# A change to a kernel

A Trainium2 kernel in raw Bass. Each change is traced through the code before it is run; then its result is given, and at the end why.

## The inputs

From the reference program:

~~~python
D_MODEL = 1024
BATCH = 1
SEQ = 256
DEPTH = 2
N_A = DEPTH // 2
N_B = DEPTH - N_A
HEAD_DIM = 64
MIX_WIDTH = D_MODEL
MEM_HEADS = 4
MEM_WIDTH = MEM_HEADS * HEAD_DIM
MEM_LEN = 256
CONV_CH = MIX_WIDTH - MEM_WIDTH
CONV_K = 3
NSA_HEADS = CONV_CH // HEAD_DIM
NSA_KV_GROUPS = 2
NSA_HPG = NSA_HEADS // NSA_KV_GROUPS
N_BRANCH = 3
NSA_Q_WIDTH = NSA_HEADS * HEAD_DIM
NSA_GATE_WIDTH = NSA_HEADS * N_BRANCH
CMP_LEN = 32
CMP_STRIDE = 16
CMP_HIDDEN = 256
SEL_BLOCK = 64
SEL_TOPK = 16
N_LOCAL_SEL = 2
WINDOW = 512
Q_BLOCK = 128
REL_BUCKETS = 32
REL_MAX_DIST = 1024
FF_DIM = 4 * D_MODEL
EPS = 1e-6
NEG = -1e30
FORCE_SCORE = 1e4
DEPTH_2 = 1
CHUNK = 64
NORM_EPS = 1e-6
RWKV_HEAD = 64
RWKV_WIDTH = D_MODEL
RWKV_HEADS = RWKV_WIDTH // RWKV_HEAD
DECAY_LORA = 64
AAA_LORA = 64
GATE_LORA = 128
RWKV_GN_EPS = 64e-5
RWKV_SPLITS = (RWKV_WIDTH, 2 * RWKV_WIDTH, 3 * RWKV_WIDTH, 3 * RWKV_WIDTH + DECAY_LORA, 3 * RWKV_WIDTH + DECAY_LORA + AAA_LORA)
SSD_WIDTH = 2 * D_MODEL
def setup_inputs(seed=0):
    out = dict(first_inputs(seed))
    for name, value in second_inputs(seed + 1).items():
        if name != "x":
            out[name + "_2"] = value
    return out
def setup_inputs(seed=0):
    import zlib
    import numpy as np
    out = dict(_drawn_inputs(seed))
    spreads = {}
    factors = {'b_q_gain': 5.214,
     'k_gain': 3.906,
     'mem_norm': 4.303,
     'mem_q_gain': 8.0,
     'mem_k_gain': 4.683,
     'b_gate_2': 3.558,
     'rwkv_w_decay_2': 4.713,
     'rwkv_k_k_2': 8.729,
     'rwkv_ln_g_2': 5.847,
     'rwkv_ln_b_2': 8.0,
     'ssd_norm_g_2': 3.428,
     'b_router_group_2': 38.469,
     'b_router_expert_2': 42.945,
     'cmp_pos': 2.811,
     'rwkv_r_k_2': 4.353,
     'ffn_norm_g_2': 4.361}
    for name, (base, spread) in spreads.items():
        noise = np.random.default_rng([zlib.crc32(name.encode()), seed]).standard_normal(out[name].shape)
        drawn = base * np.exp(spread * noise) if base else spread * noise
        out[name] = jnp.asarray(drawn.astype(out[name].dtype))
    for name, factor in factors.items():
        out[name] = (out[name] * factor).astype(out[name].dtype)
    return out
~~~

## The kernel

This version passes the check below. Parts that the changes do not touch are left out, as marked.

~~~python
from contextlib import ExitStack, contextmanager
import numpy as np
import concourse.bass as bass
from concourse import mybir
F32 = mybir.dt.float32
F32R = mybir.dt.float32r
BF16 = mybir.dt.bfloat16
I32 = mybir.dt.int32
ALU = mybir.AluOpType
ACT = mybir.ActivationFunctionType
AX = mybir.AxisListType
P = 128
S = 256
NT = S // P
D = 1024
KD = D // P
HD = 64
NEG = -1e30
EPS = 1e-6
CONV_CH = 768
NH = CONV_CH // HD
G = 2
HPG = NH // G
MW = 256
# ... lines 25 to 28 left out
CMP_L, CMP_S = 32, 16
# ... lines 30 to 33 left out
RC = RW // P
LORA = 64
CT = 64
CH = S // CT
R_COLS = 3 * RW + 2 * LORA + P
SW = 2048
SH = SW // HD
SG = 4
# ... lines 42 to 46 left out
RING = 4
SLOTS = 64
FAR = 1024.0
UC = 512
def bucket_of(dist):
    n = np.maximum(dist, 0)
    nf = np.maximum(n, 1).astype(np.float32)
    large = 16 + (np.log(nf / np.float32(16)) / np.float32(np.log(64.0)) * np.float32(16)).astype(np.int32)
    return np.where(n < 16, n, np.minimum(large, 31))
def constants():
    i = np.arange(P)
    parts = {}
    parts["ident"] = np.eye(P)
    parts["strict_incl"] = np.concatenate([i[:, None] < i[None, :], i[:, None] <= i[None, :]], 1)
    level = []
    i = np.arange(P) % CT
# ... lines 63 to 66 left out
    parts["levels"] = np.concatenate(level, 1)
    parts["strict64"] = np.concatenate([i[:, None] < i[None, 0:CT], i[:, None] <= i[None, 0:CT]], 1)
    parts["ident64"] = i[:, None] == i[None, 0:CT]
    parts["restart"] = np.broadcast_to(np.arange(S) % CT > 0, (P, S))
    i = np.arange(P)
    y = np.arange(512) - 255
    hot = np.zeros((P, 512))
    hot[np.where(y >= 0, bucket_of(y), NBK), np.arange(512)] = 1
    parts["hot"] = hot
    parts["headsel"] = np.arange(2)[None, :] == (i // HD)[:, None]
    parts["cmp_rows"] = (i[:, None] + P * np.arange(NT)[None, :]) >= CMP_L - 1
# ... lines 78 to 83 stand in the diff
    for k, v in parts.items():
        at[k] = (n, n + v.shape[1])
        n += v.shape[1]
    return np.concatenate([np.asarray(v, np.float32) for v in parts.values()], 1), at
class Chain:
    def __init__(self, eng, sem):
        self.eng, self.sem, self.n = eng, sem, 0
    def __call__(self, ins):
        self.n += 1
        ins.then_inc(self.sem, 1)
        self.eng.wait_ge(self.sem, self.n)
# ... lines 95 to 99 left out
class Stream:
    def __init__(self, slots, sems):
        self.slots, self.sems = slots, sems
        self.src = []
        self.need = {}
        self.done = {}
# ... lines 106 to 108 left out
        for n, src in enumerate(self.src):
# ... lines 110 to 113 left out
        _, kc, cols = self.src[n]
# ... lines 115 to 118 left out
    def load(self, sp, n):
        src, kc, cols = self.src[n]
        before = [u for u in range(n - RING, -1, -RING) if self.src[u] is not None][:1]
        if before and before[0] in self.done:
            sp.wait_ge(*self.done[before[0]])
# ... lines 124 to 129 left out
def program(nc, a, out, at, dumps=()):
    with ExitStack() as ctx:
        seen = {}
        def sb(name, shape, dt=F32, on=None):
            seen[name] = seen.get(name, 0) + 1
            name = name if seen[name] == 1 else f"{name}_{seen[name]}"
            return (on or ctx).enter_context(nc.sbuf_tensor(name, shape, dt))
        used, cooling = [], []
        def sem(name):
            used.append(nc.alloc_semaphore(name=f"{name}_{len(seen)}_{len(used)}"))
            return used[-1]
# ... lines 141 to 153 left out
        ps = ctx.enter_context(nc.psum_tensor("ps", [P, 8, 512], F32))
# ... lines 155 to 159 left out
        def c_(name):
            lo, hi = at[name]
            return const[:, lo:hi]
        ident = c_("ident")
        def dump(name, t):
            if name in dumps:
                dd = nc.dram_tensor("dump_" + name, list(t.shape), F32, kind="ExternalOutput").ap()
                ds = sem("dump")
                with meeting() as block:
                    @block.sync
                    def _(sp):
                        sp.dma_start(dd, t[tuple(slice(None) for _ in t.shape)]).then_inc(ds, 16)
                        sp.wait_ge(ds, 16)
# ... lines 173 to 222 left out
        def stage(name, n_jobs, produce, consume, on_vector=lambda j: j % 2 == 0, uses=(), loads=()):
            full, free_v, free_a = sem(name + "_full"), sem(name + "_free_v"), sem(name + "_free_a")
# ... lines 225 to 231 left out
                def _(pe):
                    for j in range(n_jobs):
                        if j >= n_banks:
                            b = j - n_banks
                            pe.wait_ge(free_v if on_vector(b) else free_a, nth[b])
                        produce(pe, j, bank(j)).then_inc(full, 1)
                    for u, j in dict(uses).items():
                        stream.done[u] = (full, j + 1)
                @block.vector
                def _(dve):
                    chain = Chain(dve, chain_v)
                    for j in range(n_jobs):
                        if on_vector(j):
                            dve.wait_ge(full, j + 1)
                            consume(dve, j, bank(j), chain, True).then_inc(free_v, 1)
                @block.scalar
                def _(act):
                    chain = Chain(act, chain_a)
                    for j in range(n_jobs):
                        if not on_vector(j):
                            act.wait_ge(full, j + 1)
                            consume(act, j, bank(j), chain, False).then_inc(free_a, 1)
                @block.sync
                def _(sp):
                    for dst, src in loads:
                        sp.dma_start(dst, src).then_inc(loaded, 16)
                    if uses:
                        stream.prefetch(sp, max(dict(uses)) + 1)
                    if loads:
                        sp.wait_ge(loaded, 16 * len(loads))
        def split_stage(name, units, consume, src, pair=None, depth=3, on_vector=lambda j: j % 2 == 0, loads=(),
                        act_then=None, dve_then=None):
            full, used, free_v, free_a = (sem(f"{name}_{s}") for s in ("full", "used", "free_v", "free_a"))
# ... lines 265 to 275 left out
            for _, _, products in units:
                n_used += 1
                whole[1].append((used, n_used))
                done = [p[0] for p in products if p[6]]
# ... lines 280 to 395 left out
                    def _(sp):
                        for dst, source in loads:
                            sp.dma_start(dst, source).then_inc(loaded, 16)
                        for n, (u, _, _) in enumerate(units):
                            stream.done[u] = (w_lo, 2 * (n + 1) + 1)
                        stream.prefetch(sp, units[-1][0] + 1)
                        if loads:
                            sp.wait_ge(loaded, 16 * len(loads))
# ... lines 404 to 411 left out
        def feature_chunk(pe, u, c0, width, dst, src=None):
# ... lines 413 to 416 left out
        def token_tile(pe, u, c0, width, t, dst, src=None, first=True, last=True):
# ... lines 418 to 455 left out
        for name, _, n in gain_rows:
# ... lines 457 to 475 left out
                def _(sp):
                    sp.wait_ge(x_landed, 16)
                    sp.wait_ge(bias_out, 16)
        def setup(mem, rows, table, hb):
            landed = sem("setup_landed")
            turned, taken, cleared = sem("setup_turned"), sem("setup_taken"), sem("setup_cleared")
            n = 0
            with meeting() as block:
                n_rows = len(row_list)
# ... lines 485 to 488 left out
                def _(pool):
                    pool.memset(rows[:, :, :], 0.0).then_inc(cleared, 1)
                    pool.wait_ge(cleared, 1)
                    for tile, r, k, src in on_pool:
                        pool.dma_start(rows[r:r + k, tile, :], src).then_inc(rows_landed, 16)
                    pool.wait_ge(taken, 1)
                    pool.dma_start(dist_row, hb[0:NH, :]).then_inc(bias_out, 16)
                @block.sync
                def _(sp):
                    for dst, src in [(mem[:, :, :], a["mem"][0].rearrange("(t p) d -> p t d", p=P)),
                                     (const[:, :], a["const"])]:
                        sp.dma_start(dst, src).then_inc(landed, 16)
                    sp.wait_ge(cleared, 1)
                    for tile, r, k, src in on_sp:
                        sp.dma_start(rows[r:r + k, tile, :], src).then_inc(landed, 16)
# ... lines 504 to 508 left out
                def _(act):
                    nonlocal n
                    for name, v, k in gain_rows:
                        lo = g_at[name][0]
                        act.dma_start(gains[:, lo:lo + k], everywhere(v, k)).then_inc(landed, 16)
                        n += 1
                    for i, v in enumerate((a["ssd_dt_bias_2"], a["ssd_a_log_2"])):
                        act.dma_start(ssd_cols[:, i:i + 1], bass.AP(v.tensor, v.offset, [[1, SH], [1, 1]]))\
                            .then_inc(landed, 16)
                        n += 1
                    act.dma_start(cmp2[:, :, :, :], a["cmp_w2"].rearrange("i (k p) d -> p i k d", p=P))\
                        .then_inc(landed, 16)
                    act.wait_ge(cleared, 2)
                    act.dma_start(table[0:NBK, :], a["rel_bias"]).then_inc(landed, 16)
                    n += 2
                @block.tensor
                def _(pe):
                    pe.wait_ge(cleared, 2)
                    pe.wait_ge(landed, 16 * n)
                    pe.wait_ge(rows_landed, 16 * len(on_pool))
                    pe.matmul(ps[0:NH, 3, :], table[0:NBK + 1, :], c_("hot")[0:NBK + 1, :],
                              start=True, stop=True).then_inc(turned, 1)
                    for i in range(3):
                        pe.transpose(ps[:, i, 0:P], rows[:, i, :], ident).then_inc(turned, 1)
                @block.vector
                def _(dve):
                    dve.wait_ge(cleared, 1)
                    dve.memset(table[:, :], NEG).then_inc(cleared, 1)
                    dve.wait_ge(turned, 1)
                    dve.tensor_copy(hb[0:NH, :], ps[0:NH, 3, :]).then_inc(taken, 1)
                    dve.wait_ge(turned, 4)
                    for i in range(3):
# ... lines 541 to 560 stand in the diff
                            for gname, g0, (hi, lo) in in_parts:
                                act.activation(hi[:, c, :], ps[:, c, 0:S], ACT.Copy, scale=col(gname, g0 + c))\
                                    .then_inc(led, 1)
                            if c % 2:
                                for gname, g0, dst in plain:
# ... lines 566 to 582 stand in the diff
                                for gname, g0, dst in plain:
                                    dve.tensor_scalar(dst[:, c, :], ps[:, c, 0:S], col(gname, g0 + c), None, ALU.mult)
                            for n, (gname, g0, (hi, lo)) in enumerate(in_parts):
                                dve.wait_ge(led, c * len(in_parts) + n + 1)
                                dve.scalar_tensor_tensor(lo[:, c, :], ps[:, c, 0:S], col(gname, g0 + c),
# ... lines 588 to 635 stand in the diff
            with ExitStack() as on:
                kv = sb("mem_kv", [P, 2, NT, 2 * MW], on=on)
                kn = sb("mem_kn", [P, 2, NT, MW], on=on)
                sq = sb("mem_sq", [P, 2, NT, MW], on=on)
                st = sb("mem_st", [P, 2, 2, NT, MH], on=on)
                def produce(pe, j, bank):
# ... lines 642 to 650 left out
                head_norm("mem_k", [([heads(kn[:, l])], heads(kv[:, l, :, 0:MW]), heads(sq[:, l]), st[:, l],
                                     gain("mem_k_gain", l * HD), 1.0) for l in range(2)],
                          copies=[(mem_v[:, l], kv[:, l, :, MW:]) for l in range(2)])
                def turn(pe, j, bank):
                    layer, pair = divmod(j, MW // P)
                    for t in range(NT):
                        mm = pe.transpose(bank[:, t * P:(t + 1) * P], kn[:, layer, t, pair * P:(pair + 1) * P], ident)
# ... lines 658 to 660 left out
        def attention(name, items, cat, cT=None):
            n = len(items)
            scored, added, topped, exped, scaled, turned, taken, given, emptied, chain_sem = \
                (sem(f"{name}_{s}") for s in ("scored", "added", "topped", "exped", "scaled", "turned", "taken",
# ... lines 665 to 671 left out
            with ExitStack() as on:
# ... lines 673 to 675 left out
                sums = sb(name + "_sums", [P, 2, 2 * NH], on=on)
# ... lines 677 to 692 left out
                with meeting() as block:
                    @block.tensor
                    def _(pe):
                        def scores(i):
                            it = items[i]
                            if i >= 2:
                                if items[i - 2]["kind"] == "mem":
                                    pe.wait_ge(exped, i - 1)
                                else:
                                    pe.wait_ge(added, added_after[i - 1])
# ... lines 703 to 705 left out
                        def turn(i):
                            it = items[i]
                            pe.wait_ge(scaled, i + 1)
# ... lines 709 to 717 left out
                            mm.then_inc(turned, 1)
# ... lines 719 to 738 left out
                    def _(dve):
# ... lines 740 to 773 left out
                        def scale(i):
# ... lines 775 to 809 left out
                    def _(act):
                        def exps(i):
# ... lines 812 to 820 left out
                            for s in range(2 * it["per"]):
# ... lines 822 to 826 left out
                                last = act.activation(packed(i)[:, lo:lo + it["keys"]], src, ACT.Exp,
                                                      bias=segments(top, i)[:, s:s + 1],
                                                      accum_out=segments(sums, i)[:, s:s + 1])
# ... lines 830 to 852 left out
        def add_projection(name, u0, src):
            def consume(eng, j, bank, chain, vector):
                half, t = divmod(j, NT)
# ... lines 856 to 858 left out
        def turn_into(name, src, chunks, dst, dst0=0, scale=None):
# ... lines 860 to 870 left out
        def turn_into_pair(name, src, chunks, pair, scale=None):
            turned, led, left = sem(name + "_turned"), sem(name + "_hi"), sem(name + "_lo")
            with meeting() as block:
                @block.tensor
                def _(pe):
                    for c in range(chunks):
                        if c >= 8:
                            pe.wait_ge(left, c - 7)
                        for t in range(NT):
                            mm = pe.transpose(ps[:, c % 8, t * P:(t + 1) * P], src[:, t, c * P:(c + 1) * P], ident)
                        mm.then_inc(turned, 1)
                @block.scalar
                def _(act):
                    for c in range(chunks):
                        act.wait_ge(turned, c + 1)
                        act.activation(pair[0][:, c, :], ps[:, c % 8, 0:S], ACT.Copy, scale=scale(c) if scale else 1.0)\
                            .then_inc(led, 1)
                @block.vector
                def _(dve):
                    for c in range(chunks):
                        dve.wait_ge(led, c + 1)
                        dve.scalar_tensor_tensor(pair[1][:, c, :], ps[:, c % 8, 0:S], scale(c) if scale else 1.0,
                                                 pair[0][:, c, :].bitcast(F32), ALU.mult, ALU.subtract)\
                            .then_inc(left, 1)
# ... lines 895 to 898 left out
        def mlp(layer, h_pair):
# ... lines 900 to 908 left out
            ups, rect, squared, hid_hi, hid_lo, downs, closed, w_hi, w_lo = \
# ... lines 910 to 913 left out
            with ExitStack() as on:
# ... lines 915 to 925 left out
                with meeting() as block:
# ... lines 927 to 957 left out
                    def _(act):
# ... lines 959 to 967 left out
                        def turn(i, b, last=False):
                            for m in range(nb):
                                done = i * (body * nb) + (b * nb + m + 1)
# ... lines 971 to 988 left out
                    def _(dve):
# ... lines 990 to 994 left out
                        def turn(i, b, last=False):
                            for m in range(nb):
                                done = i * (body * nb) + (b * nb + m + 1)
# ... lines 998 to 1069 left out
        def memory_queries(layer, q, qT):
            with ExitStack() as on:
                qn = sb("mq_n", [P, NT, MW], on=on)
                sq = sb("mq_sq", [P, NT, MW], on=on)
# ... lines 1074 to 1097 left out
        def shared_kv(sh, hkv):
            with ExitStack() as on2:
# ... lines 1100 to 1125 left out
                half = CMP_S // 2
                with meeting() as block:
                    @block.vector
                    def _(dve):
                        for i in range(2):
                            for g in range(G):
                                for part in range(2):
                                    src = pair[:, i, g, part * CMP_S:part * CMP_S + NC * CMP_S]\
                                        .rearrange("p (c l two) -> p l c two", c=NC, two=2)[:, :, :, 0]
                                    pos = col("cmp_pos", i * CMP_L // 2 + part * half, half)
                                    dve.tensor_tensor(flat[:, i, part * half:(part + 1) * half, g * NC:(g + 1) * NC],
                                                      src, pos.unsqueeze(2).broadcast_to([P, half, NC]), ALU.add)
# ... lines 1138 to 1175 left out
                sq = sb("kn_sq", [P, 3, NT, G, HD], on=on2)
# ... lines 1177 to 1323 left out
                    def _(pe):
                        for n in range(CH):
                            for c in range(RC):
                                for hp in range(2):
                                    mm = pe.matmul(ps[rows(hp), n, c * CT:(c + 1) * CT], y_of[rows(hp), n, c, :],
                                                   c_("ident64")[rows(hp), :], start=True, stop=True)
                            mm.then_inc(turned, 1)
                    @block.scalar
                    def _(act):
                        for n in range(CH):
                            act.wait_ge(turned, n + 1)
                            act.activation(pair[0][:, :, n * CT:(n + 1) * CT],
                                           ps[:, n].rearrange("p (c s) -> p c s", c=RC), ACT.Copy).then_inc(led, 1)
                    @block.vector
                    def _(dve):
                        for n in range(CH):
                            dve.wait_ge(led, n + 1)
                            part = slice(n * CT, (n + 1) * CT)
                            dve.tensor_tensor(pair[1][:, :, part], ps[:, n].rearrange("p (c s) -> p c s", c=RC),
                                              pair[0][:, :, part].bitcast(F32), ALU.subtract)
                project("up_rwkv", unit["up_rwkv"], None, by_a, pair=pair)
        def rwkv_prepare(on, lora, r, k, w_da, qr, bh, kh, kk, carry):
# ... lines 1346 to 1355 left out
            half = RC // 2
# ... lines 1357 to 1454 left out
                def _(pool):
                    chain = Chain(pool, chain_p)
                    chain(pool.tensor_scalar(keep[:, :], col("k_a", 0, RC), -1.0, 1.0, ALU.mult, ALU.add))
                    for c in range(RC):
                        pool.wait_ge(up_out, 2 * c + 2)
                        last = pool.tensor_scalar(kh[:, c, :], aa[:, c, :], col("k_a", c), keep[:, c:c + 1],
                                                  ALU.mult, ALU.add)
                    last.then_inc(khat, 1)
        def rwkv_chunks(on, lora, v, r, k, w_g, added, qr, bh, kh, kk, carry):
# ... lines 1464 to 1524 left out
            inv, half = (kk[:, i * P * CH * 2:(i + 1) * P * CH * 2].rearrange("p (q u n) -> p q u n", q=2, n=CT)
# ... lines 1526 to 1554 left out
            def outside(dve, i, what):
                row = lambda z: z.rearrange("p (c f) -> p c f", c=RC)
# ... lines 1557 to 1580 left out
                def _(pe):
                    for n, (g, p, s) in enumerate(order):
                        if s >= 0:
                            pe.wait_ge(taken, n - 1)
                            products(pe, g, p, s).then_inc(made, 1)
# ... lines 1586 to 1600 left out
            sq = kk[:, 0:UC].rearrange("p (c f) -> p c f", c=RC)
            states = kk[:, UC:3 * UC].rearrange("p (b q n) -> p b q n", b=2, q=2)
            seq_made, seq_taken, y_made, y_out, centred, squared, rooted, spun, work = \
# ... lines 1604 to 1721 left out
        def ssd(u_out):
            HG = SH // SG
            GW = SW // SG
            with ExitStack() as on:
# ... lines 1726 to 1826 left out
                with meeting() as block:
                    @block.sync
                    def _(sp):
                        for g in range(SG):
                            if g >= 2:
                                sp.wait_ge(segs, (g - 1) * HG)
                            sp.dma_start(acs[:, g % 2, :, :], bass.AP(acs_row.tensor, g * HG * S, [[0, P], [1, HG * S]])
                                         .rearrange("p (h s) -> p h s", h=HG)).then_inc((rows_in, rows_in2)[g % 2], 16)
                        for g in range(SG):
                            stream.done[uz + g] = (z_made, NT * (g + 1))
                        stream.prefetch(sp, uz + SG)
                    @block.tensor
                    def _(pe):
# ... lines 1840 to 1843 left out
                        pe.wait_ge(cb_taken, SG)
# ... lines 1845 to 1880 left out
                    def _(dve):
# ... lines 1882 to 1904 left out
                        def inputs(g):
                            if g >= 2:
                                dve.wait_ge(given, (g - 1) * HG)
                            for t in range(NT):
                                last = dve.tensor_tensor(per_head(xdt[:, g % 2, t, :]),
                                                         per_head(xs[:, t, g * GW:(g + 1) * GW]),
                                                         wide(dt_tok[:, 0, t, g * HG:(g + 1) * HG]), ALU.mult)
                            last.then_inc(xdts, 1)
                        def finish(g):
                            dve.wait_ge(given, (g + 1) * HG)
                            dve.wait_ge(z_opened, NT * (g + 1))
                            for t in range(NT):
                                cols_g = slice(g * GW, (g + 1) * GW)
# ... lines 1918 to 1922 left out
                        dve.wait_ge(cb_taken, SG)
                        differences(0)
                        for h in range(SH):
                            if h % HG == 0:
                                inputs(h // HG)
                            if h + 1 < SH:
                                differences(h + 1)
                            weigh(h)
                            if h % HG == 3 and h >= HG:
# ... lines 1932 to 1938 stand in the diff
                    def _(act):
                        for t in range(NT):
# ... lines 1941 to 1958 stand in the diff
                     for half in range(2) for r in range(parts)]
            split_stage(name, units, lambda eng, j, bank, chain, vector:
                        copy(eng, vector, dst[:, j % NT, (j // NT) * UC:(j // NT + 1) * UC], bank),
                        src, pair=pair, depth=depth, loads=loads)
        def merge(by_a, by_b, bias, gates):
            with ExitStack() as on:
# ... lines 1965 to 1967 left out
                def weigh(dve, j, chain):
                    branch, half = divmod(j // NT, 2)
                    part = lambda by: by[:, j % NT, half * UC:(half + 1) * UC]
# ... lines 1971 to 1979 left out
            with ExitStack() as on:
                mT = sb("mergedT", [P, KD, S], on=on)
# ... lines 1982 to 1984 left out
        def router_inputs(on):
            wr = sb("w_router", [P, KD, NR], on=on)
            row = sb("r_gain", [P, D], on=on)
            landed = sem("router_landed")
            def load(sp):
                for lo, w in ((0, a["w_router_group_2"][0]), (NG, a["w_router_expert_2"][0])):
                    n = w.shape[1]
                    sp.dma_start(wr[:, :, lo:lo + n], w.rearrange("(k p) c -> p k c", p=P)).then_inc(landed, 16)
                sp.dma_start(row[:, :], everywhere(a["ffn_norm_g_2"], D)).then_inc(landed, 16)
            def wait(sp):
                sp.wait_ge(landed, 48)
            return wr, row, load, wait
        def router(flag, scaled, h_tok, rank, wr, row, gate_parts, eye, stored):
            with ExitStack() as on:
# ... lines 1999 to 2017 left out
                summed, made_h, cut = sem("router_summed"), sem("router_h"), sem("router_cut")
                with meeting() as block:
                    @block.tensor
                    def _(pe):
                        for t in range(NT):
                            produce(pe, t, ps[:, t]).then_inc(summed, 1)
                    @block.scalar
                    def _(act):
                        for t in range(NT):
                            act.wait_ge(made_h, t + 1)
                            act.activation(h_tok[0][:, t, :], scaled[:, t, :], ACT.Copy).then_inc(cut, 1)
                        for t in range(NT):
                            act.wait_ge(made_h, NT + t + 1)
                            act.activation(h_tok[1][:, t, :], scaled[:, t, :], ACT.Copy).then_inc(cut, 1)
                    @block.vector
                    def _(dve):
                        for t in range(NT):
                            dve.tensor_tensor(scaled[:, t, :], scaled[:, t, :], row[:, :], ALU.mult).then_inc(made_h, 1)
# ... lines 2036 to 2045 left out
                work, asked, acted = sem("r_work"), sem("r_asked"), sem("r_acted")
# ... lines 2047 to 2051 left out
                    def _(act):
                        act.wait_ge(asked, 1)
                        act.activation(t4[:, :, :], t4[:, :, :], ACT.Exp).then_inc(acted, 1)
                        act.wait_ge(asked, 2)
                        act.activation(pr[:, :, :], pr[:, :, :], ACT.Exp).then_inc(acted, 1)
# ... lines 2057 to 2097 left out
                counted, ranked, turned, taken, work2 = \
# ... lines 2099 to 2147 left out
                    def _(sp):
                        sp.wait_ge(taken, 1)
                        sp.dma_start(gate_row, rows[:, :]).then_inc(stored, 16)
                        sp.wait_ge(stored, 16)
# ... lines 2152 to 2159 left out
        def experts_stage(h_tok, rank_col, more, landed_more, gate_parts, eye):
# ... lines 2161 to 2170 left out
            with ExitStack() as on:
# ... lines 2172 to 2193 left out
                def landed(n):
# ... lines 2195 to 2345 left out
        def late_experts(flag):
# ... lines 2347 to 2352 left out
            grown, opened, hid_ready, downs, weighed, rows_landed = \
                (sem("late_" + s) for s in ("grown", "opened", "hidden", "downs", "weighed", "rows_landed"))
            landed = [sem(f"late_landed_{s}") for s in range(RING)]
# ... lines 2356 to 2360 left out
            with ExitStack() as on:
# ... lines 2362 to 2367 left out
                with meeting() as block:
                    @block.tensor
                    def _(pe):
                        with pe.If(any_late(pe)):
# ... lines 2372 to 2375 left out
                            with pe.Fori(0, trips) as i:
                                for b in range(body):
                                    for kind in range(2):
                                        n = 3 * b + kind
                                        w = unit_view(n)
                                        pe.wait_ge(landed[n % RING], i * (16 * per) + 16 * (n // RING + 1))
# ... lines 2382 to 2390 left out
                                    pe.wait_ge(landed[n % RING], i * (16 * per) + 16 * (n // RING + 1))
# ... lines 2392 to 2402 left out
                    def _(act):
                        with act.If(any_late(act)):
                            with act.Fori(0, trips) as i:
                                for b in range(body):
                                    for m in range(nb):
                                        act.wait_ge(grown, i * (body * 2 * nb) + (b * 2 * nb + m + 1))
                                        act.activation(both(act_, m), ps[:, m], ACT.Silu).then_inc(opened, 1)
# ... lines 2410 to 2430 left out
                    def _(sp):
                        def load(n, i):
# ... lines 2433 to 2442 left out
                            sp.dma_start(unit_view(n), views[n % 3][i, n // 3]).then_inc(landed[n % RING], 16)
# ... lines 2444 to 2449 left out
                                for n in range(RING, 3 * body):
                                    load(n, i)
                                for n in range(RING):
                                    load(n, i + 1)
                            for n in range(RING, 3 * body):
                                load(n, trips - 1)
# ... lines 2456 to 2465 stand in the diff
                    def _(sp):
                        sp.dma_start(row[:, :], everywhere(a["final_norm_g_2"], D)).then_inc(landed, 16)
                        for t in range(NT):
                            sp.wait_ge(done, t + 1)
                            sp.dma_start(out[0, t * P:(t + 1) * P, :], y[:, t, :]).then_inc(stored, 16)
# ... lines 2471 to 2494 stand in the diff
                norm(f"mlp{layer}_norm", x, [("mlp_norm", layer * KD, h_pair)])
                mlp(layer, h_pair)
        with ExitStack() as on:
            mem = sb("mem", [P, NT, D], on=on)
            hb = sb("dist_rows", [NH, 512], on=on)
            with ExitStack() as on2:
# ... lines 2501 to 2509 left out
        with ExitStack() as on:
            sh = shared_buffers(on)
            with ExitStack() as on2:
                hkv = sb("hkv", [P, KD, S], on=on2)
                norm("n2", x, [("kv_norm", 0, hkv), ("mix_norm", KD, hT)])
# ... lines 2515 to 2535 left out
        with ExitStack() as on:
            flag = sb("late_flag", [1, 1], I32, on=on)
            with ExitStack() as on2:
# ... lines 2539 to 2543 left out
                with ExitStack() as on3:
                    scaled = sb("n5_scaled", [P, NT, D], on=on3)
                    wr, row, load_router, router_landed = router_inputs(on3)
# ... lines 2547 to 2551 left out
                    router(flag, scaled, h_tok, rank, wr, row, gate_parts, eye, sem("rows_stored"))
# ... lines 2553 to 2561 left out
def kernel(**inputs):
# ... lines 2563 to 2565 left out
    const, at = constants()
# ... lines 2567 to 2574 left out
~~~

## The check

Each version is built for the chip and then run in the instruction-level simulator with its race detector on. The run must end, and the outputs must be finite and agree with the reference within bounds. A version can fail by a data race, a semaphore race, a deadlock, NaN or inf, wrong values, a read of memory that it has not written, or a refusal by the build. The simulator fills memory that was never written with NaN and refuses most reads of bytes that still belong to an earlier tile.

## Change 1, to the kernel above

~~~diff
--- before.py
+++ after.py
@@ -78,6 +78,7 @@
     parts["desc4"] = np.broadcast_to(4.0 - np.arange(4), (P, 4))
     parts["desc8"] = np.broadcast_to(8.0 - np.arange(8), (P, 8))
     parts["ones"] = np.ones((P, P))
+    parts["minus_half"] = np.full((P, 32), -0.5)
     parts["slot_row"] = np.broadcast_to(i % SLOTS, (P, P))
     parts["noughts"] = np.zeros((P, UC))
     at, n = {}, 0
@@ -541,20 +542,21 @@
                         dve.tensor_copy(cols[:, i, :], ps[:, i, 0:P]).then_inc(taken, 1)
         def norm(name, src, outs, scaled=None, sync=None):
             with ExitStack() as on:
-                if scaled is None:
-                    scaled = sb(name + "_scaled", [P, NT, D], on=on)
-                stat = sb(name + "_stat", [P, 4, NT], on=on)
-                squares, roots, scale = sem(name + "_squares"), sem(name + "_roots"), sem(name + "_scale")
+                squared = sb(name + "_squared", [P, NT, D], on=on)
+                stat = sb(name + "_stat", [P, 2, NT], on=on)
+                diag = sb(name + "_diag", [P, NT, P], on=on)
+                squares, rooted, scale = sem(name + "_squares"), sem(name + "_rooted"), sem(name + "_scale")
                 turned, led = sem(name + "_turned"), sem(name + "_led")
                 in_parts = [o for o in outs if isinstance(o[2], list)]
                 plain = [o for o in outs if not isinstance(o[2], list)]
                 with meeting() as block:
                     @block.scalar
                     def _(act):
-                        act.activation(scaled[:, 0, :], src[:, 0, :], ACT.Square,
+                        act.activation(squared[:, 0, :], src[:, 0, :], ACT.Square, scale=D ** -0.5,
                                        accum_out=stat[:, 0, 0:1]).then_inc(squares, 1)
-                        act.wait_ge(scale, 1)
-                        act.activation(stat[:, 2, :], stat[:, 1, :], ACT.Sqrt).then_inc(roots, 1)
+                        if scaled is not None:
+                            act.wait_ge(rooted, 1)
+                            act.activation(scaled[:, 0, :], src[:, 0, :], ACT.Copy, scale=stat[:, 1, 0:1])
                         for c in range(KD):
                             if in_parts or c % 2:
                                 act.wait_ge(turned, c + 1)
@@ -566,17 +568,14 @@
                                     act.activation(dst[:, c, :], ps[:, c, 0:S], ACT.Copy, scale=col(gname, g0 + c))
                     @block.vector
                     def _(dve):
-                        dve.scalar_tensor_tensor(scaled[:, 1, :], src[:, 1, :], 1.0, src[:, 1, :], ALU.mult, ALU.mult,
-                                                 accum_out=stat[:, 0, 1:2]).then_inc(squares, 1)
-                        dve.wait_ge(squares, NT)
-                        dve.tensor_scalar(stat[:, 1, :], stat[:, 0, :], 1.0 / D, EPS, ALU.mult, ALU.add)\
-                            .then_inc(scale, 1)
-                        dve.wait_ge(roots, 1)
-                        dve.reciprocal(stat[:, 3, :], stat[:, 2, :]).then_inc(scale, 1)
-                        dve.wait_ge(scale, 2)
+                        dve.scalar_tensor_tensor(squared[:, 1, :], src[:, 1, :], 1.0 / D, src[:, 1, :],
+                                                 ALU.mult, ALU.mult, accum_out=stat[:, 0, 1:2]).then_inc(squares, 1)
+                        dve.wait_ge(rooted, 1)
                         for t in range(NT):
-                            dve.tensor_scalar(scaled[:, t, :], src[:, t, :], stat[:, 3, t:t + 1], None, ALU.mult)\
+                            dve.tensor_scalar(diag[:, t, :], ident, stat[:, 1, t:t + 1], None, ALU.mult)\
                                 .then_inc(scale, 1)
+                        if scaled is not None:
+                            dve.tensor_scalar(scaled[:, 1, :], src[:, 1, :], stat[:, 1, 1:2], None, ALU.mult)
                         for c in range(KD):
                             if c % 2 == 0:
                                 dve.wait_ge(turned, c + 1)
@@ -588,48 +587,57 @@
                                                          hi[:, c, :].bitcast(F32), ALU.mult, ALU.subtract)
                     @block.tensor
                     def _(pe):
-                        for t in range(NT):
-                            pe.wait_ge(scale, 3 + t)
-                            for c in range(KD):
-                                mm = pe.transpose(ps[:, c, t * P:(t + 1) * P], scaled[:, t, c * P:(c + 1) * P], ident)
-                                if t == NT - 1:
-                                    mm.then_inc(turned, 1)
+                        for c in range(KD):
+                            for t in range(NT):
+                                if c == 0:
+                                    pe.wait_ge(scale, t + 1)
+                                mm = pe.matmul(ps[:, c, t * P:(t + 1) * P], src[:, t, c * P:(c + 1) * P], diag[:, t, :],
+                                               start=True, stop=True)
+                            mm.then_inc(turned, 1)
+                    @block.gpsimd
+                    def _(pool):
+                        pool.wait_ge(squares, NT)
+                        pool.tensor_scalar(stat[:, 0, :], stat[:, 0, :], EPS, None, ALU.add).then_inc(squares, 1)
+                        pool.wait_ge(squares, NT + 1)
+                        pool.tensor_tensor(stat[:, 1, :], stat[:, 0, :], c_("minus_half")[:, 0:NT], ALU.pow)\
+                            .then_inc(rooted, 1)
                     @block.sync
                     def _(sp):
                         if sync:
                             sync(sp)
         def head_norm(name, items, copies=()):
-            sums, means, roots, scale = (sem(f"{name}_{s}") for s in ("squares", "means", "roots", "scale"))
+            sums, means, added, roots, scale = (sem(f"{name}_{s}") for s in ("squares", "means", "added", "roots", "scale"))
             with meeting() as block:
                 @block.scalar
                 def _(act):
                     for dst, src, sq, st, g, k in items:
-                        act.activation(sq, src, ACT.Square).then_inc(sums, 1)
+                        act.activation(sq, src, ACT.Square, scale=HD ** -0.5 / k).then_inc(sums, 1)
+                @block.gpsimd
+                def _(pool):
                     for n, (dst, src, sq, st, g, k) in enumerate(items):
-                        act.wait_ge(means, 2 * n + 2)
-                        act.activation(st[:, 1], st[:, 0], ACT.Sqrt).then_inc(roots, 1)
+                        pool.wait_ge(means, n + 1)
+                        n_heads = st.shape[-1]
+                        half = c_("minus_half")[:, 0:NT * n_heads].rearrange("p (t h) -> p t h", h=n_heads)
+                        pool.tensor_scalar(st[:, 0], st[:, 0], EPS / (k * k), None, ALU.add).then_inc(added, 1)
+                        pool.wait_ge(added, n + 1)
+                        pool.tensor_tensor(st[:, 1], st[:, 0], half, ALU.pow).then_inc(roots, 1)
                 @block.vector
                 def _(dve):
                     for n, (dst, src, sq, st, g, k) in enumerate(items):
                         dve.wait_ge(sums, n + 1)
                         dve.tensor_reduce(st[:, 0], sq, AX.X, ALU.add).then_inc(means, 1)
-                        dve.wait_ge(means, 2 * n + 1)
-                        dve.tensor_scalar(st[:, 0], st[:, 0], 1.0 / HD / (k * k), EPS / (k * k), ALU.mult, ALU.add)\
-                            .then_inc(means, 1)
                     for dst, src in copies:
                         dve.tensor_copy(dst, src)
                     at = 0
                     for n, (dst, src, sq, st, g, k) in enumerate(items):
                         shape = list(src.shape)
                         dve.wait_ge(roots, n + 1)
-                        dve.reciprocal(st[:, 0], st[:, 1]).then_inc(scale, 1)
+                        dve.tensor_tensor(sq, src, st[:, 1].unsqueeze(3).broadcast_to(shape), ALU.mult)\
+                            .then_inc(scale, 1)
                         dve.wait_ge(scale, at + 1)
-                        dve.tensor_tensor(sq, src, st[:, 0].unsqueeze(3).broadcast_to(shape), ALU.mult)\
-                            .then_inc(scale, 1)
-                        dve.wait_ge(scale, at + 2)
                         for d in dst:
                             dve.tensor_tensor(d, sq, g.unsqueeze(1).unsqueeze(1).broadcast_to(shape), ALU.mult)
-                        at += 2
+                        at += 1
         def heads(v):
             return v.rearrange("p t (h d) -> p t h d", d=HD)
         def memory(memT):
@@ -1932,7 +1940,7 @@
                                 finish(h // HG - 1)
                         finish(SG - 1)
                 sums, scaled, rooted = sem("sn_sums"), sem("sn_scaled"), sem("sn_rooted")
-                st = sb("ssd_st", [P, 3, NT, SG], on=on)
+                st = sb("ssd_st", [P, 2, NT, SG], on=on)
                 junk = xs
                 with meeting() as block:
                     @block.scalar
@@ -1941,18 +1949,19 @@
                             for g in range(SG):
                                 act.activation(junk[:, t, g * GW:(g + 1) * GW], u_out[:, t, g * GW:(g + 1) * GW],
                                                ACT.Square, accum_out=st[:, 0, t, g:g + 1]).then_inc(sums, 1)
-                        act.wait_ge(scaled, 1)
-                        act.activation(st[:, 2], st[:, 1], ACT.Sqrt).then_inc(rooted, 1)
                     @block.vector
                     def _(dve):
-                        dve.wait_ge(sums, NT * SG)
-                        dve.tensor_scalar(st[:, 1], st[:, 0], 1.0 / GW, EPS, ALU.mult, ALU.add).then_inc(scaled, 1)
-                        dve.wait_ge(rooted, 1)
-                        dve.reciprocal(st[:, 0], st[:, 2]).then_inc(scaled, 1)
-                        dve.wait_ge(scaled, 2)
                         for t in range(NT):
+                            dve.wait_ge(sums, (t + 1) * SG)
+                            dve.tensor_scalar(st[:, 0, t], st[:, 0, t], 1.0 / GW, EPS, ALU.mult, ALU.add).then_inc(scaled, 1)
+                            dve.wait_ge(rooted, t + 1)
                             v = u_out[:, t, :].rearrange("p (g n) -> p g n", g=SG)
-                            dve.tensor_tensor(v, v, st[:, 0, t, :].unsqueeze(2).broadcast_to([P, SG, GW]), ALU.mult)
+                            dve.tensor_tensor(v, v, st[:, 1, t, :].unsqueeze(2).broadcast_to([P, SG, GW]), ALU.mult)
+                    @block.gpsimd
+                    def _(pool):
+                        for t in range(NT):
+                            pool.wait_ge(scaled, t + 1)
+                            pool.tensor_tensor(st[:, 1, t], st[:, 0, t], c_("minus_half")[:, 0:SG], ALU.pow).then_inc(rooted, 1)
         def project(name, u0, src, dst, parts=1, pair=None, depth=3, loads=()):
             units = [(u0 + half * parts + r, r * KD, [(half * NT + t, "token", 0, UC, t, r == 0, r == parts - 1)
                                                       for t in range(NT)])
@@ -2456,10 +2465,10 @@
         def final_norm():
             with ExitStack() as on:
                 row = sb("final_gain", [P, D], on=on)
-                sq = sb("final_sq", [P, D], on=on)
-                st = sb("final_st", [P, 4, NT], on=on)
+                sq = sb("final_sq", [P, NT, D], on=on)
+                st = sb("final_st", [P, 2, NT], on=on)
                 y = sb("final_y", [P, NT, D], on=on)
-                landed, sums, scaled, rooted, done = (sem("final_" + s) for s in ("landed", "sums", "scaled", "rooted", "done"))
+                landed, sums, rooted, done = (sem("final_" + s) for s in ("landed", "sums", "rooted", "done"))
                 stored = sem("stored")
                 with meeting() as block:
                     @block.sync
@@ -2471,24 +2480,23 @@
                         sp.wait_ge(stored, 16 * NT)
                     @block.scalar
                     def _(act):
-                        for t in range(NT):
-                            if t:
-                                act.wait_ge(sums, t)
-                            act.activation(sq[:, :], x[:, t, :], ACT.Square, accum_out=st[:, 0, t:t + 1])\
-                                .then_inc(sums, 1)
-                        act.wait_ge(scaled, 1)
-                        act.activation(st[:, 2, :], st[:, 1, :], ACT.Sqrt).then_inc(rooted, 1)
+                        act.activation(sq[:, 0, :], x[:, 0, :], ACT.Square, scale=D ** -0.5, accum_out=st[:, 0, 0:1])\
+                            .then_inc(sums, 1)
                     @block.vector
                     def _(dve):
-                        dve.wait_ge(sums, NT)
-                        dve.tensor_scalar(st[:, 1, :], st[:, 0, :], 1.0 / D, EPS, ALU.mult, ALU.add).then_inc(scaled, 1)
+                        dve.scalar_tensor_tensor(sq[:, 1, :], x[:, 1, :], 1.0 / D, x[:, 1, :], ALU.mult, ALU.mult,
+                                                 accum_out=st[:, 0, 1:2]).then_inc(sums, 1)
                         dve.wait_ge(rooted, 1)
-                        dve.reciprocal(st[:, 3, :], st[:, 2, :]).then_inc(scaled, 1)
-                        dve.wait_ge(scaled, 2)
                         dve.wait_ge(landed, 16)
                         for t in range(NT):
-                            dve.scalar_tensor_tensor(y[:, t, :], x[:, t, :], st[:, 3, t:t + 1], row[:, :],
+                            dve.scalar_tensor_tensor(y[:, t, :], x[:, t, :], st[:, 1, t:t + 1], row[:, :],
                                                      ALU.mult, ALU.mult).then_inc(done, 1)
+                    @block.gpsimd
+                    def _(pool):
+                        pool.wait_ge(sums, NT)
+                        pool.tensor_scalar(st[:, 0, :], st[:, 0, :], EPS, None, ALU.add).then_inc(sums, 1)
+                        pool.wait_ge(sums, NT + 1)
+                        pool.tensor_tensor(st[:, 1, :], st[:, 0, :], c_("minus_half")[:, 0:NT], ALU.pow).then_inc(rooted, 1)
         def block_mlp(layer):
             with ExitStack() as on:
                 h_pair = [sb("mlp_h_" + part, [P, KD, S], F32R, on=on) for part in ("hi", "lo")]
~~~

### Trace

1. The diff in order.
 - `constants` gains `minus_half`, 32 columns of -0.5, between `ones` and `slot_row`.
 - `norm`: buffers `squared` [P,2,1024], `stat` [P,2,2] and `diag` [P,2,128]; semaphore `roots` becomes `rooted`. ACT scales the square and optionally writes `scaled[:,0]`. DVE makes two diagonals and optionally `scaled[:,1]`. PE runs c outer and t inner, with matmuls into banks 0 to 7. Pool computes a power.
 - `head_norm`: the square carries the scale; new semaphore `added`; Pool takes over epsilon and root; the `means` and `scale` counts shrink.
 - SSD norm: `st` has 2 planes, the work goes tile by tile, and Pool does the power.
 - `final_norm`: `sq` [P,2,1024], `st` [P,2,2]; the squares are split over ACT and DVE; Pool does the root.

2. Constants. Are offsets elsewhere broken by the insertion? `at[k] = (n, n + v.shape[1])` is computed from `parts`, and `c_` reads `at`, so every later name moves consistently. Growth is 128 bytes per partition. The bytes arrive through `(const[:, :], a["const"])` in `setup`, where PE waits for `landed` before its first constant read. The allocation line for `const` is left out. The old `norm` already read `ident` from the same tensor, so its norms needed `const` resident too.

3. `norm`, the `squares` counter. ACT adds 1 after tile 0 and DVE adds 1 after tile 1. Pool waits for 2, which needs both, so the arrival order does not matter. Pool then adds epsilon in place and reaches 3, and `pool.wait_ge(squares, NT + 1)` holds the power until that write is complete. The Trainium skill (GPSIMD engine reference) says consecutive Pool instructions are no barrier between cores; here each partition stays with one core and a wait is present as well. No other engine waits on `squares`. Closed by the two waits.

4. Pool operands. `stat` and `minus_half` are SBUF, so the ban on PSUM for GpSimd is not touched. Shapes are [P,2] on all three. Is `ALU.pow` legal in a Pool `tensor_tensor`? The Trainium skill does not say which ALU functions the Pool form accepts. Nothing printed refuses it, but the point remains a risk. The base is mean plus 1e-6, which is positive, so a fractional power yields no NaN.

5. Arithmetic of `norm`. ACT: `scale=D ** -0.5` is 1/32, so the sum of (x/32)² is sum x²/1024, the mean. DVE: (x · 1/1024) · x with accumulation gives the same mean. EPS is added once, and the power -0.5 is the old reciprocal square root. The two accumulator columns `stat[:, 0, 0:1]` and `stat[:, 0, 1:2]` are disjoint.

6. The `rooted` readers. Pool adds 1. DVE waits for 1 before it uses `stat[:, 1, t:t + 1]` as pointer scalar, and ACT waits for 1 before `scale=stat[:, 1, 0:1]`. Stale pointer scalars are therefore excluded. When `scaled` is None, ACT does not need the value and has no wait.

7. PE product. A matmul gives lhsT.T @ rhs: `src[:, t, c*P:(c+1)*P]` is token by feature, and its transpose times the diagonal is feature by token with token n scaled by its own root. That is the old transpose of a scaled tile. Both operands are fp32, and the diagonal is fully written as `ident` times a scalar, zeros included.
 - Trip c=0: wait `scale` 1, write bank 0 columns 0:128; wait `scale` 2, write columns 128:256; `turned` is 1.
 - Trip c=4: no new wait is needed, as both diagonals are complete; bank 4 is written and `turned` is 5.
 - Trip c=7: bank 7, `turned` is 8.
 Does the second `start=True` harm the first half? It clears bits, not data, over the bank (PSUM page of the Trainium skill). The first half was a closed product and no later matmul adds to it. Data stays readable.

8. Bank collisions. Consumers wait `turned >= c + 1`, which follows both writes into bank c, while PE moves to bank c+1. The old order revisited every bank for t=1; the new order does not revisit any. On the pair route DVE still follows `led`. The index `c * len(in_parts) + n + 1` and the increments on ACT are unaltered. The extra ACT copy to `scaled` carries no `led` increment, so the count is intact.

9. The external `scaled` for `n5`. ACT writes tile 0 and DVE tile 1, neither with an increment. Who reads them? `router` begins with produce and later `dve.tensor_tensor(scaled[:, t, :], ...)`, in a later `meeting()`. The body of `meeting` is left out. Other plain results of `norm`, such as `dst[:, c, :]`, also cross the block end without increments, including from these two engines, so the value depends on the same hand-over. Inside the norm, nothing reads `scaled` any more: PE reads `src`.

10. `head_norm` counts. With two items as in `mem_k`: ACT gives `sums` 1, 2. DVE waits 1, reduces, `means` 1; waits 2, reduces, `means` 2. Pool for n=0 waits `means` 1, adds epsilon, `added` 1, waits 1, powers, `roots` 1; n=1 likewise with 2. DVE then waits `roots` 1, multiplies, `scale` 1, waits `at + 1` = 1, writes dst, `at` = 1; the second waits for `scale` 2. The last values agree and no cycle forms, since Pool needs only the first DVE loop.
 Could DVE overwrite `sq` or a source while ACT still squares? The first loop waits for every `sums` before the second starts, so all squares are over.

11. `head_norm` values and shapes. (x · HD^-0.5 / k)² summed is mean/k²; plus EPS/k², to the power -0.5, gives k/sqrt(mean+EPS), as before. `st[:, l]` in `memory` is [P,2,NT,MH], so `n_heads` is 4 and `half` is [P,2,4] from 8 columns. For 12 query heads it would be 24 columns, and 32 hold up to 16 heads. `st[:, 1].unsqueeze(3)` matches the 4-D source. Other call sites are partly left out.

12. SSD norm. `sums` comes from ACT alone in program order. At t=0 DVE waits 4, rescales `st[:, 0, 0]`, `scaled` 1; Pool powers, `rooted` 1; DVE rewrites `u_out[:, 0]`. Does ACT still read it? Its four reads of tile 0 completed at `sums` 4, and the remaining ones touch tile 1. At t=1 DVE waits 8, then `scaled` 2 and `rooted` 2. The slices [P,4] match `minus_half[:, 0:SG]`. The old third plane has no reader left in the printed hunk.

13. `final_norm`. ACT fills `sq[:,0]`, DVE `sq[:,1]`; `sums` is 2, Pool takes it to 3, `rooted` is 1. DVE then waits for `rooted` and `landed`, writes y with `done` 1 and 2, and SP stores follow. The removed `scaled` semaphore has no surviving wait.

14. Space. Ordinary norms grow by about 1 KiB; `n5` grows by about 9 KiB because `squared` is no longer shared with `scaled`; `final_norm` grows 4 KiB. The live total at `n5` cannot be formed from the printed lines. One more semaphore per `head_norm` is small.

15. Weighing. No ordering fault or value fault follows. The riskiest new access is the pointer read of `stat[:, 1, t:t + 1]` written by another engine, closed by `dve.wait_ge(rooted, 1)`. What remains open is the acceptance of `pow` on Pool and the unseen space at `n5`; neither is shown to fail. The forecast is a pass.

Verdict before the run: it passes the check (chance of passing: 83 in 100).

### Result

The version was refused by the build.

~~~text
AssertionError: tensor_tensor partition size mismatch: AP[0] has 15 partitions, AP[2] has 128 partitions
  line 2523, in program: shared_kv(sh, hkv)
  line 1192, in shared_kv: head_norm("kn", items, copies=[(sh["v"][b][:, :, :], kv[:, :, (2 * n + 1) * P:(2 * n + 2) * P])
  line 615, in head_norm: @block.gpsimd
  line 623, in _: pool.tensor_tensor(st[:, 1], st[:, 0], half, ALU.pow).then_inc(roots, 1)
~~~

## Trying a fix

The build refuses the power in `head_norm`, reached from `shared_kv` with the name "kn". By `AP[0]` and `AP[2]`, a 15-partition operand of `pool.tensor_tensor(st[:, 1], st[:, 0], half, ALU.pow)` meets `half` with 128. The change's `half` slices only columns of `c_("minus_half")`, so it keeps all P partitions; the removed square root and reciprocal had no full-height second tensor. Step 11 checked only full-height `memory` items. The 15 is likely the compressed-key count, (256 - 32) / 16 + 1. That item may also hold one tile, while `half` fixes `NT`. A repair can give `half` the first three extents of `st[:, 1]`, which `unsqueeze(3)` against a 4-D source shows to be 3-D. Slicing there serves every caller. The other printed powers use statistics allocated with P partitions and matching columns.

~~~diff
--- before.py
+++ after.py
@@ -617,6 +617,7 @@
                     for n, (dst, src, sq, st, g, k) in enumerate(items):
                         pool.wait_ge(means, n + 1)
-                        n_heads = st.shape[-1]
-                        half = c_("minus_half")[:, 0:NT * n_heads].rearrange("p (t h) -> p t h", h=n_heads)
+                        n_rows, n_tiles, n_heads = st[:, 1].shape
+                        half = c_("minus_half")[0:n_rows, 0:n_tiles * n_heads]\
+                            .rearrange("p (t h) -> p t h", h=n_heads)
                         pool.tensor_scalar(st[:, 0], st[:, 0], EPS / (k * k), None, ALU.add).then_inc(added, 1)
                         pool.wait_ge(added, n + 1)
~~~

`half` now takes its partitions, tiles and heads from `st[:, 1]`, so the 15-partition item gets 15 rows of -0.5 and full items keep their former slice. No count, wait or allocation changes. The largest printed need, 24 columns, fits the 32. The build stopped before the later norms, so the space at `n5`, the simulator's treatment of `pow` on Pool and a race remain possible second faults. A start partition other than 0 in a left-out item is unlikely. Chance of passing: 80 in 100.

The patched version passed the check.

The pass confirms that shaping `half` by `st[:, 1]` cures the fault; the patched version was not run on a chip. The patch gives up no overlap and no part of the change, and the printed code shows no other place to mend. That the 15 rows are compressed keys, and may hold one tile, was a marked guess at left-out lines. "Step 11 checked only full-height `memory` items" is too narrow: it also counted "24 columns" for 12 query heads. That 24 is step 11's supposition, not a "printed need": no printed call of `head_norm` shows an item that takes so many columns.

## Why change 1 failed

The rule comes from the message: the tensor operands of a `tensor_tensor` must have the same partition count. A slice that opens with `:` keeps the constant's full height, whatever the item. Before the change ACT took the root of `st[:, 0]` into `st[:, 1]` and DVE took the reciprocal, so each operand came from the item and an item of fewer rows fitted.

On a chip. The build refuses this version, so no program exists and nothing reaches a chip.

The trace in hindsight. Step 11 went wrong. It tested `half` against `mem_st` and a supposed 12-head query case, then ended with "Other call sites are partly left out". Two printed facts spoke against resting there: `half` carries a fixed `[:, 0:NT * n_heads]` while the other operands of that Pool code take their shape from the item, and `shared_kv` handles compressed keys, with `NC` blocks packed as `g * NC:(g + 1) * NC`. The inputs' SEQ, CMP_LEN and CMP_STRIDE give 15 blocks, so a tile shorter than 128 rows was to be expected. The item's own allocation is in left-out lines, so that it passes through `head_norm` was likely, not certain.

Step 15 named the `stat` pointer read as the riskiest access and left the `half` operand and the unseen call sites out of what it called open, so its forecast of a pass was wrong. Its open points, `pow` on Pool and the space at `n5`, were not the cause: the patched version leaves both as they were and passed.

To carry over. When a helper used by several callers gains a full-size constant as a tensor operand, compare its partition and tile counts with each caller's item, short tiles included; a slice with `:` and a fixed NT beside operands shaped by the item is the sign.
